# A change to a kernel

A Trainium2 kernel in raw Bass. Each change is traced through the code before it is run; then its result is given, and at the end why.

## The inputs

From the reference program:

~~~python
D_MODEL = 1024
BATCH = 1
SEQ = 512
DEPTH = 2
CHUNK = 64
Q_BLOCK = 128
EPS = 1e-6
ML_HEADS = 4
ML_HD = 256
ML_W = ML_HEADS * ML_HD
ML_CONV = 4
GLA_HEADS = 4
GLA_DK = 64
GLA_DV = 128
GLA_WK = GLA_HEADS * GLA_DK
GLA_W = GLA_HEADS * GLA_DV
GLA_RANK = 16
GLA_TAU = 16.0
DSA_HEADS = 4
DSA_HD = 128
DSA_W = DSA_HEADS * DSA_HD
IDX_HEADS = 8
IDX_DIM = 64
TOPK_MAX = 256
REL_BUCKETS = 32
REL_MAX_DIST = 128
D_MIX = ML_W + GLA_W + DSA_W
COLUMN_LAYOUT = (
    ('ml_q', ML_W), ('ml_k', ML_W), ('ml_v', ML_W), ('ml_o', ML_W), ('ml_z', ML_W),
    ('ml_i', ML_HEADS), ('ml_f', ML_HEADS),
    ('gla_q', GLA_WK), ('gla_k', GLA_WK), ('gla_v', GLA_W), ('gla_a', GLA_RANK), ('gla_r', GLA_W),
    ('dsa_q', DSA_W), ('dsa_k', DSA_W), ('dsa_v', DSA_W), ('dsa_z', DSA_W),
    ('idx_q', IDX_HEADS * IDX_DIM), ('idx_k', IDX_DIM), ('idx_w', IDX_HEADS),
)
N_IN = sum(width for _, width in COLUMN_LAYOUT)
DEPTH_2 = 1
RWKV_HEAD_DIM = 64
DECAY_LORA = 64
N_DIR = 2
def setup_inputs(seed=0):
    out = dict(first_inputs(seed))
    for name, value in second_inputs(seed + 1).items():
        if name != "x":
            out[name + "_2"] = value
    return out
def setup_inputs(seed=0):
    import zlib
    import numpy as np
    out = dict(_drawn_inputs(seed))
    spreads = {}
    factors = {'ml_conv_b': 6.492,
     'ml_b_i': 64.0,
     'ml_norm_g': 3.843,
     'gla_b_a': 8.0,
     'gla_norm_g': 6.122,
     'dsa_q_g': 8.0,
     'dsa_k_g': 8.0,
     'rel_bias': 5.349,
     'rwkv_w2_2': 22.35,
     'rwkv_a2_2': 8.0,
     'rwkv_k_k_2': 16.924,
     'rwkv_k_a_2': 3.056,
     'rwkv_ln_w_2': 15.224,
     'rwkv_ln_b_2': 64.0,
     'da_lq2_2': 3.403,
     'da_lk2_2': 6.97,
     'da_subln_w_2': 12.445,
     'norm_ple_2': 200.0,
     'da_lq1_2': 3.726,
     'da_lk1_2': 3.182,
     'norm_ffn_2': 3.507,
     'rwkv_r_k_2': 3.645}
    for name, (base, spread) in spreads.items():
        noise = np.random.default_rng([zlib.crc32(name.encode()), seed]).standard_normal(out[name].shape)
        drawn = base * np.exp(spread * noise) if base else spread * noise
        out[name] = jnp.asarray(drawn.astype(out[name].dtype))
    for name, factor in factors.items():
        out[name] = (out[name] * factor).astype(out[name].dtype)
    return out
~~~

## The kernel

This version passes the check below. Parts that the changes do not touch are left out, as marked.

~~~python
from contextlib import ExitStack, contextmanager
import math
import concourse.bass as bass
from concourse import mybir
F32 = mybir.dt.float32
F32R = mybir.dt.float32r
ALU = mybir.AluOpType
ACT = mybir.ActivationFunctionType
AX_X = mybir.AxisListType.X
P = 128
S = 512
T = S // P
D = 1024
KD = D // P
# ... lines 15 to 21 left out
NRAW = 3
NSPLIT = 2
WORK, ARENA = 30, 50
NB = 8
EPS = 1e-6
ML_H, ML_T = 4, 8
GLA_H = 4
# ... lines 29 to 56 left out
DONE = object()
# ... lines 58 to 60 left out
        self.eng, self.sem, self.n = eng, sem, 0
# ... lines 62 to 81 left out
class Side:
    def __init__(self, names, tensor=None, scalar=None, vector=None):
        self.names, self.tensor, self.scalar, self.vector = names, tensor, scalar, vector
def together(*sides):
    def run(engine):
        def program(eng, sem):
            left = [(side.tensor, side.scalar, side.vector)[engine](eng, sem) for side in sides]
            while left:
                left = [p for p in left if next(p, DONE) is not DONE]
                yield
        return program
    return Side([n for side in sides for n in side.names], run(0), run(1), run(2))
def turns(n):
    for _ in range(n):
        yield
def later(side, granules):
    def shift(program, n):
        def shifted(eng, sem):
            yield from turns(n)
# ... lines 101 to 107 stand in the diff
        jobs += unit["jobs"]
        for n in range(unit["granules"]):
            unit_of.append((u, n))
            inner = sum(1 for a, b in unit_of if b < units[a]["granules"] - 1)
            done_at.append(("jobs", len(jobs)) if n == unit["granules"] - 1 else ("inner", inner))
    assert len(unit_of) == len(weights)
    bank, before, last_in = [], [], {}
    for u in units:
        for n, _ in enumerate(u["jobs"]):
            b = u["in"][n] if "in" in u else len(bank) % u.get("banks", banks)
            before.append(last_in.get(b))
            bank.append(b)
            last_in[b] = len(bank) - 1
    total = list(weights) + list(ahead)
    to_split = len(weights) + (NSPLIT if ahead else 0)
    loaded, split = (0, 0) if begun is None else (NRAW, begun_split)
    def raw_of(g):
        return (g + (begun or 0)) % NRAW
    def split_of(g):
        return (g + (begun or 0)) % NSPLIT
    def loads_of(g):
        return 16 * ((g - loaded) // NRAW + 1)
    def of(eng, upto):
        return sum(1 for job in jobs[:upto] if job.get(eng))
    side = side or Side([], *[(lambda eng, sem: iter(())) for _ in range(3)])
    loads = norm or ()
    with stage(nc, *side.names, *(arrivals.names if arrivals else ()), "loaded", "xn_ready", "mm_ready", "tile_free", "granule_used", "act_evac", "dve_evac", "dve_own", "high_ready", "low_ready", "x_high", "late", "stored",
               "x_low", "constants_set", *[f"raw{i}_loaded" for i in range(NRAW)], *[f"arrived{k}" for k in range(len(arrive))]) as (block, sem):
# ... lines 136 to 139 left out
        def _(sp):
            for k, (dst, src) in enumerate(arrive):
# ... lines 142 to 144 left out
            for g, src in enumerate(total):
                if g < loaded or (arrive and g == 0):
                    continue
                if g - NRAW >= split:
                    sp.wait_ge(sem["low_ready"], 2 * (g - NRAW + 1 - split))
                for at, (name, value), dst, extra in late:
                    if at == g:
                        sp.wait_ge(sem[name], value)
                        sp.dma_start(dst, extra).then_inc(sem["late"], 16)
# ... lines 154 to 156 left out
            for name, value, dst, src in stores:
                sp.wait_ge(sem[name], value)
                sp.dma_start(dst, src).then_inc(sem["stored"], 16)
            if stores:
                sp.wait_ge(sem["stored"], 16 * len(stores))
            if late:
                sp.wait_ge(sem["late"], 16 * len(late))
# ... lines 164 to 167 left out
        def _(pe):
            g = 0
            beside = side.tensor(pe, sem)
            for u, unit in enumerate(units):
                for n in range(unit["granules"]):
# ... lines 173 to 184 left out
                    for at, (i, k) in enumerate(order):
# ... lines 186 to 196 left out
                        if all_first and u + n + i + k == 0:
                            pe.wait_ge(sem["x_low"], len(splits))
# ... lines 199 to 220 left out
        def _(act):
            def high(g):
                if g >= loaded:
                    act.wait_ge(sem[f"raw{raw_of(g)}_loaded"], loads_of(g))
                act.activation(m.wh[:, split_of(g), :], m.raw[:, raw_of(g), :], ACT.Copy).then_inc(sem["high_ready"], 1)
            beside = side.scalar(act, sem)
            held_at = {g - 1: program(act, sem) for g, program in held}
            if arrivals:
                lead = arrivals.scalar(act, sem)
                next(lead)
                high(0)
                next(lead)
                high(1)
                next(lead)
            for n, (x, h, l) in enumerate(splits[0:4] if scaled else ()):
                act.wait_ge(sem["xn_ready"], n + 1)
                act.activation(h, x, ACT.Copy).then_inc(sem["x_high"], 1)
            for g in range(split, 0 if arrivals else min(NSPLIT, len(weights))):
                high(g)
            if constants:
                act.wait_ge(sem["constants_set"], len(constants))
            for n, (x, h, l) in enumerate(splits):
                if scaled and n < 4:
                    continue
                if scaled:
                    act.wait_ge(sem["xn_ready"], min(n + 1, KD))
                act.activation(h, x, ACT.Copy).then_inc(sem["x_high"], 1)
            for g, (u, n) in enumerate(unit_of):
                next(beside, DONE)
                if n == units[u]["granules"] - 1:
                    for i, job in enumerate(units[u]["jobs"]):
                        if job.get("act"):
                            j = units[u]["first"] + i
                            act.wait_ge(sem["mm_ready"], j + 1)
                            job["act"](act, job["out"](m.ps[:, bank[j], :])).then_inc(sem["act_evac"], 1)
                if g in held_at:
                    next(held_at[g])
                if g + NSPLIT < to_split:
                    wait_used(act, g)
                    high(g + NSPLIT)
                if g in held_at:
                    next(held_at[g], DONE)
            for _ in beside:
                pass
        @block.gpsimd
        def _(pool):
            for dst, value in constants:
                pool.memset(dst, value).then_inc(sem["constants_set"], 1)
            for g in range(split, to_split):
                if g >= NSPLIT:
                    wait_used(pool, g - NSPLIT)
                pool.wait_ge(sem["high_ready"], g + 1 - split)
# ... lines 273 to 278 stand in the diff
            if arrivals:
                for _ in arrivals.vector(dve, sem):
                    pass
            beside = side.vector(dve, sem)
            if scaled:
                by, rstd, program = scaled
                lead = program(dve, sem)
                for n, (x, h, l) in enumerate(splits):
                    if n >= 4:
                        dve.wait_ge(sem["x_low"], n - 3)
                    dve.scalar_tensor_tensor(out=x, in0=m.xT[:, n, :], scalar=by[:, n:n + 1], in1=rstd,
                                             op0=ALU.mult, op1=ALU.mult).then_inc(sem["xn_ready"], 1)
                    if n:
                        x, h, l = splits[n - 1]
                        dve.wait_ge(sem["x_high"], n)
                        dve.tensor_tensor(l, x, h.bitcast(F32), ALU.subtract).then_inc(sem["x_low"], 1)
                    next(lead, DONE)
                x, h, l = splits[-1]
                dve.wait_ge(sem["x_high"], len(splits))
# ... lines 298 to 300 left out
            for n, (x, h, l) in enumerate(() if scaled else splits):
                dve.wait_ge(sem["x_high"], n + 1)
                dve.tensor_tensor(l, x, h.bitcast(F32), ALU.subtract).then_inc(sem["x_low"], 1)
            for u, n in unit_of:
                if n == units[u]["granules"] - 1:
                    for i, job in enumerate(units[u]["jobs"]):
                        j = units[u]["first"] + i
                        if job.get("dve"):
                            if job.get("act"):
                                dve.wait_ge(sem["act_evac"], of("act", j + 1))
# ... lines 311 to 316 stand in the diff
def feature_job(src, col, width=P, kt=4, kw=256, **evac):
    def ops(n, wh, wl):
        wh, wl = (w.rearrange("p (k n) -> p k n", n=kw)[:, :, col:col + width] for w in (wh, wl))
        return [(n * kt + k, [(wh[:, k, :], src.high(n * kt + k)), (wl[:, k, :], src.high(n * kt + k)),
                              (wh[:, k, :], src.low(n * kt + k))]) for k in range(kt)]
    return dict(ops=ops, out=(lambda ps: ps[0:width, :]), **evac)
def token_job(src, t, col=0, width=256, kt=4, kw=256, **evac):
    ts = slice(t * P, (t + 1) * P)
# ... lines 325 to 331 left out
def copy_to(dst, scale=None):
    if scale is None:
        return dict(act=lambda e, ps: e.activation(dst, ps, ACT.Copy))
    return dict(act=lambda e, ps: e.activation(dst, ps, ACT.Copy, scale=scale))
# ... lines 336 to 349 left out
def head_norms(nc, m, items, width, post, rs, eps=None):
    with stage(nc, "sq_ready", "sum_ready", "log_ready", "rstd_ready", "tile_done", "dve_own") as (block, sem):
        g = len(items[0])
        @block.scalar
        def _(act):
            for i, tiles in enumerate(items):
                if i >= 2:
                    act.wait_ge(sem["sum_ready"], i - 1)
                for n, x in enumerate(tiles):
                    act.activation(m.tmp[:, (i % 2) * 2 + n, :], x, ACT.Square).then_inc(sem["sq_ready"], 1)
            for i in range(len(items)):
                act.wait_ge(sem["sum_ready"], i + 1)
                act.activation(rs[:, i, :], m.ps[:, i % 8, :], ACT.Ln, bias=m.eps if eps is None else eps, scale=1.0 / width).then_inc(sem["log_ready"], 1)
            act.wait_ge(sem["log_ready"], len(items))
            for i in range(len(items)):
                act.activation(rs[:, i, :], rs[:, i, :], ACT.Exp, scale=-0.5).then_inc(sem["rstd_ready"], 1)
# ... lines 366 to 379 left out
def norm_side(m, name, items, width, post, squares, rs, bank, starts, ready, order):
# ... lines 381 to 394 left out
    def scalar(act, sem):
        turn = 0
        for i in range(len(items) + 1):
# ... lines 398 to 407 left out
            if i:
                act.wait_ge(sem[total], i)
                act.activation(rs[i - 1], m.ps[:, bank, :], ACT.Ln, bias=m.eps, scale=1.0 / width).then_inc(sem[log], 1)
            if i < len(items):
                for n in range(g):
                    act.activation(squares[:, (i * g + n) % 2, :], items[i][n], ACT.Square).then_inc(sem[sq], 1)
        act.wait_ge(sem[log], len(items))
        for n, i in enumerate(order):
            if n and n % 4 == 0:
                yield
            act.activation(rs[i], rs[i], ACT.Exp, scale=-0.5).then_inc(sem[rstd], 1)
# ... lines 419 to 430 left out
def split_side(name, items):
    high, low = f"{name}_high", f"{name}_low"
    def scalar(act, sem):
        turn = 0
        for turn_at, ready, x, h, l in items:
# ... lines 436 to 440 left out
            act.activation(h, x, ACT.Copy).then_inc(sem[high], 1)
# ... lines 442 to 451 left out
    return Side([high, low], lambda pe, sem: iter(()), scalar, vector)
def arrival_sides(m, name, bank, gain, xn, squares):
    done, high, low, sq, added, total, log, rstd = (f"{name}_{n}" for n in ("xn", "high", "low", "sq", "added", "sum", "log", "rstd"))
    pairs = KD // 2
    def lead_scalar(act, sem):
        def squared(k):
            act.wait_ge(sem[f"arrived{k + 1}"], 16)
            act.activation(squares[:, k, :], m.xT[:, k, :], ACT.Square).then_inc(sem[sq], 1)
        def to_high(k):
            act.wait_ge(sem[done], k + 1)
            act.activation(m.x.high(k), xn[:, k, :], ACT.Copy).then_inc(sem[high], 1)
# ... lines 463 to 475 left out
    def lead_vector(dve, sem):
        dve.wait_ge(sem["arrived0"], 16)
        def by_gain(k):
            dve.wait_ge(sem[f"arrived{k + 1}"], 16)
            dve.tensor_scalar(xn[:, k, :], m.xT[:, k, :], gain[:, k:k + 1], None, ALU.mult).then_inc(sem[done], 1)
# ... lines 481 to 492 left out
    def tensor(pe, sem):
        yield from turns(4)
        pe.wait_ge(sem["arrived9"], 16)
        pe.wait_ge(sem[added], KD - 1)
        pe.matmul(m.ps[:, bank, :], m.ones, squares[:, 0, :], start=True, stop=True).then_inc(sem[total], 1)
    def scalar(act, sem):
        yield from turns(2)
        act.wait_ge(sem[total], 1)
        act.activation(m.tmp[:, 0, :], m.ps[:, bank, :], ACT.Ln, bias=m.eps, scale=1.0 / D).then_inc(sem[log], 1)
        act.wait_ge(sem[log], 1)
        act.activation(m.tmp[:, 1, :], m.tmp[:, 0, :], ACT.Exp, scale=-0.5).then_inc(sem[rstd], 1)
    nothing = lambda eng, sem: iter(())
    return Side([], nothing, lead_scalar, lead_vector), Side([done, high, low, sq, added, total, log, rstd], tensor, scalar, nothing)
def renormalise_side(m, name, gain, xn, at, inner, jobs):
    done, high, low = (f"{name}_{n}" for n in ("again", "again_high", "again_low"))
    def scalar(act, sem):
        yield from turns(at + 3)
        for k in range(KD):
# ... lines 511 to 517 left out
            act.activation(m.x.high(k), xn[:, k, :], ACT.Copy).then_inc(sem[high], 1)
        yield
    def vector(dve, sem):
        yield from turns(at + 2)
        dve.wait_ge(sem[name + "_rstd"], 1)
        dve.wait_ge(sem[name + "_low"], KD)
# ... lines 524 to 534 left out
    return Side([done, high, low], lambda pe, sem: iter(()), scalar, vector)
def scaled_side(m, name, bank, ends, counts, gain, xn, keep=None, loads=0):
    sq, taken, pair, total, log, rstd, done, high, low = (f"{name}_{n}" for n in ("sq", "taken", "pair", "sum", "log", "rstd", "xn", "high", "low"))
    acc, two = m.rs[:, 1, :], (m.tmp[:, 2, :], m.tmp[:, 3, :])
    pairs = KD // 2
    def tensor(pe, sem):
        yield from turns(2 * ends[-1] + 4)
        pe.wait_ge(sem[taken], pairs)
        pe.matmul(m.ps[:, bank, :], m.ones, acc, start=True, stop=True).then_inc(sem[total], 1)
    def scalar(act, sem):
        turn = 0
        for u in range(pairs):
# ... lines 547 to 551 left out
            for k in range(2):
                act.wait_ge(sem["dve_evac"], counts[u] - 1 + k)
                act.activation(two[k], m.xT[:, 2 * u + k, :], ACT.Square).then_inc(sem[sq], 1)
            for k in range(2 * u, 2 * u + 2):
                act.wait_ge(sem[done], k + 1)
                act.activation(m.x.high(k), xn[:, k % 4, :], ACT.Copy).then_inc(sem[high], 1)
        yield
        act.wait_ge(sem[total], 1)
        act.activation(m.tmp[:, 0, :], m.ps[:, bank, :], ACT.Ln, bias=m.eps, scale=1.0 / D).then_inc(sem[log], 1)
        act.wait_ge(sem[log], 1)
        act.activation(m.tmp[:, 1, :] if keep is None else keep, m.tmp[:, 0, :], ACT.Exp, scale=-0.5).then_inc(sem[rstd], 1)
        yield
    def vector(dve, sem):
        turn = 0
        for u in range(pairs):
# ... lines 567 to 570 left out
            if loads and u == 0:
                dve.wait_ge(sem["late"], 16 * loads)
            if u >= 2:
                dve.wait_ge(sem[low], 2 * u - 2)
            for k in range(2 * u, 2 * u + 2):
                dve.tensor_scalar(xn[:, k % 4, :], m.xT[:, k, :], gain[:, k:k + 1], None, ALU.mult).then_inc(sem[done], 1)
            dve.wait_ge(sem[sq], 2 * u + 2)
            if u == 0:
                dve.tensor_tensor(acc, two[0], two[1], ALU.add).then_inc(sem[taken], 1)
            else:
                dve.wait_ge(sem[taken], u)
                dve.tensor_tensor(two[0], two[0], two[1], ALU.add).then_inc(sem[pair], 1)
                dve.wait_ge(sem[pair], u)
                dve.tensor_tensor(acc, acc, two[0], ALU.add).then_inc(sem[taken], 1)
            for k in range(2 * u, 2 * u + 2):
                dve.wait_ge(sem[high], k + 1)
                dve.tensor_tensor(m.x.low(k), xn[:, k % 4, :], m.x.high(k).bitcast(F32), ALU.subtract).then_inc(sem[low], 1)
        yield
        dve.wait_ge(sem[rstd], 1)
        if loads:
            dve.wait_ge(sem["late"], 16 * (loads + 1))
        yield
# ... lines 593 to 599 stand in the diff
        pe.matmul(m.ps[:, bank, :], m.ones, acc, start=True, stop=False)
        for k in range(2):
            pe.wait_ge(sem["fin_sq"], KD - 1 + k)
            ins = pe.matmul(m.ps[:, bank, :], m.ones, two[k], start=False, stop=(k == 1))
        ins.then_inc(sem["fin_sum"], 1)
    def scalar(act, sem):
        turn = 0
        for u in range(pairs):
# ... lines 608 to 626 stand in the diff
        turn = 0
        for u in range(pairs):
            while turn < ends[u]:
                yield
                turn += 1
            for f in range(2 * u, 2 * u + 2):
                dve.wait_ge(sem["sigmoid_ready"], f + 1)
                if f == 0:
                    dve.wait_ge(sem["act_evac"], act_jobs)
# ... lines 636 to 641 stand in the diff
                    dve.tensor_tensor(acc, two[0], two[1], ALU.add).then_inc(sem["fin_taken"], 1)
                else:
                    dve.wait_ge(sem["fin_taken"], u)
                    own.op(dve.tensor_tensor(two[0], two[0], two[1], ALU.add))
# ... lines 646 to 658 stand in the diff
    def conv(dve, ps, own):
        own.op(dve.tensor_scalar(acc, ps, cw[:, 48 + i:49 + i], cb[:, i:i + 1], ALU.mult, ALU.add))
        for back in range(1, 4):
            own.wait()
            c = cw[:, (3 - back) * 16 + i:(3 - back) * 16 + i + 1]
            ins = dve.scalar_tensor_tensor(out=acc[:, back:S], in0=ps[:, 0:S - back], scalar=c, in1=acc[:, back:S],
                                           op0=ALU.mult, op1=ALU.add)
            if back < 3:
# ... lines 667 to 669 left out
def distance_bias_side(m, banks, vec, loads):
    bucket, rel, flip, halves = m.bias_bucket, m.bias_rel, m.bias_flip, m.rs[0:4, 1:3, 0:320]
    def tensor(pe, sem):
        yield from turns(6)
        pe.wait_ge(sem["late"], 16 * loads)
        for a in range(2):
            ins = pe.matmul(m.ps[0:4, banks[a], 0:320], rel, bucket[:, a, :], start=True, stop=True)
        ins.then_inc(sem["vec_ready"], 1)
        yield from turns(30)
        pe.wait_ge(sem["late"], 16 * (loads + 1 + DSA_H))
        pe.wait_ge(sem["relu_ready"], (T - 1) * IDX_H)
        for h in range(DSA_H):
            if h >= 2:
                pe.wait_ge(sem["flipped"], h - 1)
            pe.matmul(m.ps[:, banks[h % 2], :], flip, m.bias_toep[:, h, :], start=True, stop=True).then_inc(sem["flip_ready"], 1)
            if h == 1:
                yield from turns(2)
    def scalar(act, sem):
        yield
        act.wait_ge(sem["late"], 16 * loads)
        yield from turns(3)
        act.wait_ge(sem["vec_ready"], 1)
        for a in range(2):
            act.activation(halves[:, a, :], m.ps[0:4, banks[a], 0:320], ACT.Copy).then_inc(sem["vec_copied"], 1)
        yield from turns(15)
        for h in range(DSA_H):
            act.wait_ge(sem["flip_ready"], h + 1)
            act.activation(m.bias_toep[:, h, :], m.ps[:, banks[h % 2], :], ACT.Copy).then_inc(sem["flipped"], 1)
# ... lines 698 to 702 left out
    for h in range(DSA_H):
        src = bass.AP(tensor=flat.tensor, offset=flat.offset + h * 640, ap=[[1, P], [1, S]])
        bounce.append((9, ("late", 16 * (loads + 1)), m.bias_toep[:, h, :], src))
    return Side(["vec_ready", "vec_copied", "flip_ready", "flipped"], tensor, scalar, lambda dve, sem: iter(())), bounce
def mlstm_rows(m):
    return (m.rows[0:ML_H, n, :] for n in range(6))
def mlstm_gates(m, bank, jobs_before_qk, dve_base=0):
# ... lines 710 to 736 left out
    def scalar(act, sem):
# ... lines 738 to 740 left out
        own.op(act.activation(lf, ab, ACT.Exp, scale=-1.0))
        own.wait()
        act.activation(lf, lf, ACT.Ln, bias=1.0).then_inc(sem["log_ready"], 1)
        yield from turns(4)
        act.wait_ge(sem["u_ready"], 1)
        own.op(act.activation(em, em, ACT.Exp, scale=-1.0))
# ... lines 747 to 762 left out
def mlstm_last(m, bank, start):
    den, em, scale = m.ps[0:ML_H, 5, :], m.rows[0:ML_H, 1, :], m.rs[0:ML_H, 2, :]
# ... lines 765 to 778 left out
    return Side(["last_own", "den_ready"], tensor, lambda act, sem: iter(()), vector)
def mlstm_side(m, after, act_jobs, dve_jobs, flips=0):
# ... lines 781 to 829 left out
    def scalar(act, sem):
        yield from turns(after)
        def numerators(h):
            act.wait_ge(sem["ml_num_done"], T * (h + 1))
            act.activation(m.yT[:, 2 * h:2 * h + 2, :], m.ps[:, 3:5, :], ACT.Copy).then_inc(sem["ml_num_copied"], 1)
        for n, (h, j) in enumerate(steps):
            act.wait_ge(sem["ml_arg_ready"], n + 1)
            a = m.tmp[:, n % 2, 0:S - j * P]
            act.activation(a, a, ACT.Exp, scale=-1.0).then_inc(sem["ml_exp_ready"], 1)
# ... lines 839 to 887 left out
def mlstm_norm(m, bank, start):
# ... lines 889 to 906 left out
    def scalar(act, sem):
        yield from turns(start)
        for h in range(ML_H):
# ... lines 910 to 912 left out
            for e in range(2):
                act.activation(m.ml_squares[:, e, :], m.yT[:, 2 * h + e, :], ACT.Square).then_inc(sem["ml_sq"], 1)
            yield from turns(2)
        act.wait_ge(sem["ml_total"], 1)
        act.activation(rstd, rstd, ACT.Ln).then_inc(sem["ml_log"], 1)
        act.wait_ge(sem["ml_log"], 1)
        act.activation(rstd, rstd, ACT.Exp, scale=-0.5).then_inc(sem["ml_rstd"], 1)
# ... lines 920 to 935 left out
def gla_side(m, banks, qkv_jobs, act_jobs):
# ... lines 937 to 943 left out
    def tensor(pe, sem):
# ... lines 945 to 950 left out
        for i in range(2):
            pe.wait_ge(sem["scaled"], 2 * i + 2)
# ... lines 953 to 979 left out
        pe.wait_ge(sem["scaled"], 4)
# ... lines 981 to 1010 left out
    def vector(dve, sem):
# ... lines 1012 to 1026 left out
        for i in range(2):
# ... lines 1028 to 1030 left out
            dve.scalar_tensor_tensor(out=q[:, i, :], in0=q[:, i, :], scalar=64 ** -0.5, in1=eq[:, i, :],
                                     op0=ALU.mult, op1=ALU.mult).then_inc(sem["scaled"], 1)
            dve.tensor_tensor(k[:, i, :], k[:, i, :], ek[:, i, :], ALU.mult).then_inc(sem["scaled"], 1)
# ... lines 1034 to 1064 left out
    def scalar(act, sem):
# ... lines 1066 to 1071 left out
        for i in range(2):
            act.activation(ek[:, i, :], ek[:, i, :], ACT.Ln, bias=1.0).then_inc(sem["gla_log_ready"], 1)
        yield
        for i in range(2):
            act.wait_ge(sem["gla_cum_ready"], i + 1)
            act.activation(ek[:, i, :], eq[:, i, :], ACT.Exp, scale=-1.0 / 16).then_inc(sem["gla_exp_ready"], 1)
            act.wait_ge(sem["gla_exp_ready"], 2 * i + 1)
            act.activation(eq[:, i, :], eq[:, i, :], ACT.Exp, scale=1.0 / 16).then_inc(sem["gla_exp_ready"], 1)
        yield
        for i in range(2):
            act.wait_ge(sem["gla_tr_ready"], i + 1)
            act.activation(ktok[:, i, :], AB[i], ACT.Copy).then_inc(sem["copied"], 1)
        yield from turns(6)
        act.wait_ge(sem["read_done"], NCH - 1)
        for h in range(GLA_H):
            act.activation(z[:, h % 2, :] if h < 2 else ek[:, h % 2, :], o[h], ACT.Square).then_inc(sem["gla_sq"], 1)
        yield
        for h in range(GLA_H):
# ... lines 1090 to 1092 left out
            act.activation(m.gla_rs[:, h, :], AB[h % 2], ACT.Ln, bias=m.eps, scale=1.0 / 128).then_inc(sem["gla_log"], 1)
        yield
        act.wait_ge(sem["gla_log"], GLA_H)
        for h in range(GLA_H):
            act.activation(m.gla_rs[:, h, :], m.gla_rs[:, h, :], ACT.Exp, scale=-0.5).then_inc(sem["gla_rstd"], 1)
# ... lines 1098 to 1102 left out
DSA_AT, GLA_AT = 12, 32
# ... lines 1104 to 1115 left out
def index_side(m, banks, turn_bank, start, base=0, constants_in=0):
# ... lines 1117 to 1119 left out
    def tensor(pe, sem):
        yield from turns(2 * start + 1)
        if constants_in:
            pe.wait_ge(sem["late"], 16 * constants_in)
# ... lines 1124 to 1136 left out
    def scalar(act, sem):
        yield from turns(start)
        for n, (t, h) in enumerate(steps):
# ... lines 1140 to 1142 left out
            act.activation(m.tmp[:, n % 4, 0:(t + 1) * P], m.ps[:, banks[n % R], 0:(t + 1) * P], ACT.Relu).then_inc(sem["relu_ready"], 1)
# ... lines 1144 to 1172 left out
def topk_side(m):
# ... lines 1174 to 1194 left out
    return Side(["topk_own"], lambda pe, sem: iter(()), lambda act, sem: iter(()), vector)
def dsa_side(m, banks):
    q, k, v, off = m.dsa_q, m.dsa_k, m.dsa_v, m.dsa_off
    sbank, tbank, obank = (m.ps[:, b, :] for b in banks)
    scale = 128 ** -0.5
# ... lines 1200 to 1267 left out
    def scalar(act, sem):
        for g in range(N + 3):
# ... lines 1270 to 1279 left out
            if 0 <= n:
# ... lines 1281 to 1285 left out
                act.activation(m.probT[:, 0:t + 1, t * P:(t + 1) * P], src, ACT.Copy).then_inc(sem["tr_copied"], 1)
# ... lines 1287 to 1309 left out
def rwkv_keys_side(m, banks, base=0):
    kk, k, v = m.rw_kk, m.rw_u[:, 4:8, :], m.rw_u[:, 8:12, :]
    two20 = 2.0 ** 20
    square = m.rw_kds
    temps, first = m.rw_first_temps, m.rw_first
    kds = (m.rw_kds[:, 0, :], m.rw_kd1)
    def vector(dve, sem):
# ... lines 1317 to 1334 left out
        for i in range(4):
            dve.wait_ge(sem["keys_sum"], i + 1)
            dve.tensor_scalar(m.tmp[:, i, :], m.ps[:, banks[i], :], 1e-24, None, ALU.max).then_inc(sem["clamped"], 1)
        yield
        for i in range(4):
            dve.wait_ge(sem["inv_ready"], i + 1)
            dve.tensor_tensor(kk[:, i, :], kk[:, i, :], m.tmp[:, i, :], ALU.mult).then_inc(sem["keys_done"], 1)
# ... lines 1342 to 1368 left out
    def scalar(act, sem):
# ... lines 1370 to 1374 left out
        for n in range(4):
            act.wait_ge(sem["lora_ready"], n + 1)
            act.activation(temps[n % 2][n // 2], m.ps[:, banks[n], :], ACT.Sigmoid,
                           bias=m.c2(("w0", "a0")[n // 2], 8)[:, 4 * (n % 2):4 * (n % 2) + 1]).then_inc(sem["first_sig_ready"], 1)
        yield from turns(3)
        for i in range(4):
            act.wait_ge(sem["kk0_ready"], i + 1)
            act.activation(square[:, i, :], kk[:, i, :], ACT.Square).then_inc(sem["keys_sq"], 1)
        yield from turns(2)
        for i in range(4):
            act.wait_ge(sem["clamped"], i + 1)
            act.activation(m.tmp[:, i, :], m.tmp[:, i, :], ACT.Ln, scale=two20).then_inc(sem["keys_log"], 1)
        act.wait_ge(sem["keys_log"], 4)
        for i in range(4):
            act.activation(m.tmp[:, i, :], m.tmp[:, i, :], ACT.Exp, scale=-0.5, bias=m.ten_ln2).then_inc(sem["inv_ready"], 1)
# ... lines 1390 to 1434 left out
class Way:
    def __init__(self, m, d):
        self.d, self.bank = d, 4 * d
# ... lines 1438 to 1459 left out
    def MbT_bet(self, p, hh, t):
        first = (8 * self.d + 4) * S + 256 * hh + 64 * turn_of(t)
        apart = (8 * self.d + 6) * S + P * t + 64 * hh - first
# ... lines 1463 to 1485 left out
def rwkv_stage(nc, m, ahead):
# ... lines 1487 to 1494 left out
    with stage(nc, "dve_own", "pool_own", "lora_ready", "turn_ready", "sig_ready", "gs_ready", "s_ready", "yi_ready", "yi_taken",
# ... lines 1496 to 1505 left out
        def _(pe):
# ... lines 1507 to 1589 left out
            def beside(i, slot):
# ... lines 1591 to 1710 left out
        def _(act):
            def sigmoids(i, x):
                for w, src in zip(ways, (m.ps[:, 2, :], m.ps[:, 7, :])):
                    act.wait_ge(sem["lora_ready"], 4 * (i - 1) + 2 * x + w.d + 1)
                    act.activation((w.sg, w.a)[x], src, ACT.Sigmoid,
                                   bias=m.c2(("w0", "a0")[x], 8)[:, 4 * w.d + i:4 * w.d + i + 1]).then_inc(sem["sig_ready"], 1)
# ... lines 1717 to 1739 left out
            def beside(i, slot):
# ... lines 1741 to 1849 left out
        def _(dve):
# ... lines 1851 to 1876 left out
            def beside(i, slot):
# ... lines 1878 to 1883 left out
                late = {(0, 1): (2, 0), (0, 2): (2, 1), (0, 4): (2, 2), (0, 7): (2, 3), (1, 0): (3, 0), (1, 7): (3, 1), (1, 8): (3, 2),
# ... lines 1885 to 1951 left out
def rwkv_finish_side(m, bank):
# ... lines 1953 to 2001 left out
    def scalar(act, sem):
# ... lines 2003 to 2005 left out
        for i in range(4):
            act.wait_ge(sem["d_ready"], i + 1)
            act.activation(work[:, i, :], y[:, i, :], ACT.Square).then_inc(sem["y_sq"], 1)
        yield
        for i in range(4):
            act.wait_ge(sem["var_ready"], i + 1)
            act.activation(m.tmp[:, i, :], m.ps[:, bank + i, :], ACT.Ln, scale=1.0 / 64, bias=m.gn_eps).then_inc(sem["var_log"], 1)
        act.wait_ge(sem["var_log"], 4)
        for i in range(4):
            act.activation(m.tmp[:, i, :], m.tmp[:, i, :], ACT.Exp, scale=-0.5).then_inc(sem["y_rstd"], 1)
# ... lines 2016 to 2064 left out
def diff_side(m, banks, qk_jobs):
    q, k, v = m.da_q, m.da_k, m.da_v
    scale = 64 ** -0.5
    nlam, gain = m.cols[:, 13:14], m.cols[:, 27:28]
# ... lines 2069 to 2074 left out
    def tensor(pe, sem):
        yield from turns(2 * ROPE_AT + 1)
        pe.wait_ge(sem["act_evac"], qk_jobs)
        pe.wait_ge(sem["late"], 48)
# ... lines 2079 to 2091 left out
        for g in range(END):
# ... lines 2093 to 2110 left out
            if n >= 0 and steps[n][1] == T - 1:
                pe.wait_ge(sem["head_sq"], steps[n][0] + 1)
                pe.matmul(obank, m.ones, m.tmp[:, 2, :], start=True, stop=True).then_inc(sem["head_sum"], 1)
# ... lines 2114 to 2122 left out
    def scalar(act, sem):
        yield from turns(ROPE_AT + 1)
        act.wait_ge(sem["lam_sum"], 1)
        act.activation(m.cols[:, 10:12], tbank[:, 0:2], ACT.Exp).then_inc(sem["lam_exp"], 1)
        yield from turns(DIFF_AT - ROPE_AT - 1)
        for g in range(END):
# ... lines 2129 to 2137 left out
            if 0 <= n < N:
# ... lines 2139 to 2142 left out
                act.activation(m.probT[:, :, t * P:(t + 1) * P], by_tile(tbank), ACT.Copy).then_inc(sem["tr_copied"], 1)
            n = g - 3
            if 0 <= n < N and steps[n][1] == T - 1:
                h = steps[n][0]
                act.wait_ge(sem["o_taken"], h + 1)
                act.activation(m.tmp[:, 2, :], m.da_y[:, h, :], ACT.Square).then_inc(sem["head_sq"], 1)
            n = g - 4
            if n >= 0 and steps[n][1] == T - 1:
                h = steps[n][0]
                act.wait_ge(sem["head_sum"], h + 1)
                act.activation(m.da_rstd[h], obank, ACT.Ln, bias=m.sub_eps, scale=1.0 / 128).then_inc(sem["head_log"], 1)
                act.wait_ge(sem["head_log"], h + 1)
                act.activation(m.da_rstd[h], m.da_rstd[h], ACT.Exp, scale=-0.5).then_inc(sem["head_rstd"], 1)
# ... lines 2156 to 2242 left out
def build(nc, w_first, w_second, small1, small2, consts, rel, xT, pT, vec_scratch, out, tap=None):
    m = Memory()
    STAGES[0] = 0
    with ExitStack() as ctx:
        def sb(name, shape):
            return ctx.enter_context(nc.sbuf_tensor(name, shape, F32))
        m.xT = sb("xT_sb", [P, KD, S])
# ... lines 2250 to 2256 left out
        two = "p (g a) n -> p g (a n)"
# ... lines 2258 to 2269 left out
        m.tmp = sb("tmp", [P, 4, S])
        rs_at = nc.sbuf_base
        rs = sb("rs", [P, 3, S])
        m.rs = rs
        m.cols = sb("cols", [P, 32])
# ... lines 2275 to 2277 left out
        m.eps, m.gn_eps, m.sub_eps, m.ten_ln2 = (scal[:, n:n + 1] for n in range(4))
        m.ps = ctx.enter_context(nc.psum_tensor("ps", [P, 8, S], F32))
# ... lines 2280 to 2358 left out
        def first_products(layer):
            units = features(m.x, lambda i: m.idx_q[:, i, :], 4, copy_to)
# ... lines 2361 to 2368 left out
            weights = w1(layer, 34, 2) + w1(layer, 36, 1)[0:1] + w1(layer, 8, 2) + w1(layer, 0, 8) + w1(layer, 10, 2)
# ... lines 2370 to 2379 left out
        def second_and_next(layer, begun, after, weights_after, gain, xn, loads, side_after, keep=None, ahead=()):
# ... lines 2381 to 2413 left out
            if keep is None:
                late = [(at, ("low_ready", 2), *loads[0]), (end - 8, ("gla_out", GLA_H), *loads[1])]
            else:
                late = [(at, ("low_ready", 2), *loads[0]), (end - 8, ("gla_out", GLA_H), *loads[1]), (end + 4, ("mm_ready", jobs + KD), *loads[2])]
# ... lines 2418 to 2421 left out
            product_stage(nc, m, second_weights(layer) + weights_after, both + after, banks=4, begun=begun, late=late, ahead=ahead,
                          side=together(mlstm_last(m, 6, start=DSA_AT), topk_side(m), dsa_norms(m, 7, start=2, q_jobs=0),
# ... lines 2424 to 2440 left out
        units, weights = first_products(0)
        arrivals, first_sum = arrival_sides(m, "next", 7, m.c1("norm_g", 8), m.normed, arena[:, 0:8, :])
        again = renormalise_side(m, "next", m.c1("norm_g", 8), m.normed, 0, 2, 4)
        product_stage(nc, m, weights, units, side=together(first_sum, again, distances, first_sides(constants_in=len(bias_in)),
                                    mlstm_side(m, granules(units), count(units, "act"), count(units, "dve"), flips=DSA_H)), banks=4, ahead=second_weights(0)[:NRAW],
                      norm=[small_in[0][1]], arrive=[small_in[0][0]] + [(m.xT[:, k, :], xT[k, :, :]) for k in range(KD)] + ones, arrivals=arrivals, constants=scalars,
                      late=[(3, ("low_ready", 2), *load) for load in bias_in] + bounce)
        begun = len(weights)
        for layer in range(DEPTH - 1):
            units, weights = first_products(layer + 1)
            begun = second_and_next(layer, begun, units, weights, m.c1("norm_g", 8), m.normed, small_in[layer + 1], first_sides,
                                    ahead=second_weights(layer + 1)[:NRAW])
# ... lines 2453 to 2477 left out
        cols = features(m.x, lambda i: arena[:, i, :], 8, copy_to) + tokens(m.x, m.da_v, 1)
# ... lines 2479 to 2484 left out
        outs = features(m.merged, lambda i: m.xT[:, i, :], 8, add_to)
# ... lines 2486 to 2491 left out
        to_ffn = scaled_side(m, "ffn", 7, [outs_at + 2 * n + 1 for n in range(4)], [gated_jobs - KD + 2 * n + 2 for n in range(4)],
                             m.c2("norm_ffn", 8), arena[:, 38:42, :])
        rstd = m.tmp[:, 1, :]
# ... lines 2495 to 2505 left out
        for half in range(2):
            ups = features(m.x, lambda i: i, 16, relu2)
            downs = [unit(feature_job(m.hidden, 0, kt=8, kw=P, **add_to(m.xT[:, f, :]))) for f in range(KD)]
            downs[0]["needs"] = lambda tile, first=gated_jobs + half * (16 + KD): ("dve_evac", first + tile + 1)
# ... lines 2510 to 2512 left out
        ffn_end, ffn_jobs = start + granules(ffn), gated_jobs + count(ffn, "dve")
        downs_at = ffn_end - 2 * KD
        to_ple = scaled_side(m, "ple", 7, [downs_at + 4 * n + 3 for n in range(4)], [ffn_jobs - KD + 2 * n + 2 for n in range(4)],
                             m.c2("norm_ple", 8), arena[:, 44:48, :])
        to_pp = split_side("pp", [(downs_at + 1, [("late", 80), ("dve_evac", ffn_jobs - KD)], m.p[:, k, :], m.pp.high(k), m.pp.low(k)) for k in range(2)])
        def scaled_to(dst):
            return dict(dve=lambda e, ps, own: e.tensor_tensor(dst, ps, rstd, ALU.mult))
        projected = [unit(*[feature_job(m.pp, P * j, kt=2, kw=512, **copy_to(m.embedding[:, f + j, :])) for j in range(4)], granules=1) for f in (0, 4)]
        projected[0]["needs"] = lambda tile: ("pp_low", tile + 1)
# ... lines 2522 to 2532 stand in the diff
        early = arena[:, 38:42, :]
        beside, finish = rwkv_finish_side(m, 4)
# ... lines 2535 to 2541 stand in the diff
    a = {n: np.asarray(v) for n, v in inputs.items()}
    f32 = np.float32
    def columns(w, cols):
        out = np.zeros((D, 256), f32)
        for at, lo, hi in cols:
            out[:, at:at + hi - lo] = w[:, lo:hi]
        return out.reshape(KD, P, 256).transpose(1, 0, 2).reshape(P, SLOT)
    def wide(w, lo):
        both = w[:, lo:lo + 512].reshape(KD, P, 512).transpose(1, 0, 2).reshape(P, 2 * SLOT)
# ... lines 2551 to 2563 left out
    for layer in range(DEPTH):
# ... lines 2565 to 2571 left out
        packed = np.zeros((D, P), f32)
        for at, name, n in ((0, "ik", 64), (64, "f", 4), (68, "ga", 16), (84, "iw", 8), (96, "i", 4)):
            packed[:, at:at + n] = w[:, o[name]:o[name] + n]
        packed = packed.reshape(KD, P, P).transpose(1, 0, 2).reshape(P, GRAN)
# ... lines 2576 to 2629 left out
def constants():
# ... lines 2631 to 2684 left out
~~~

## The check

Each version is built for the chip and then run in the instruction-level simulator with its race detector on. The run must end, and the outputs must be finite and agree with the reference within bounds. A version can fail by a data race, a semaphore race, a deadlock, NaN or inf, wrong values, a read of memory that it has not written, or a refusal by the build. The simulator fills memory that was never written with NaN and refuses most reads of bytes that still belong to an earlier tile.

## Change 1, to the kernel above

~~~diff
--- before.py
+++ after.py
@@ -101,7 +101,7 @@
             yield from program(eng, sem)
         return shifted
     return Side(side.names, shift(side.tensor, 2 * granules), shift(side.scalar, granules), shift(side.vector, granules))
-def product_stage(nc, m, weights, units, splits=(), all_first=False, side=None, banks=NB, norm=None, begun=None, begun_split=NSPLIT, ahead=(), late=(), held=(), stores=(), scaled=None, arrive=(), arrivals=None, constants=()):
+def product_stage(nc, m, weights, units, splits=(), all_first=False, side=None, banks=NB, norm=None, begun=None, begun_split=NSPLIT, ahead=(), late=(), held=(), stores=(), scaled=None, arrive=(), arrivals=None, constants=(), last_pool=None):
     jobs, done_at, unit_of = [], [], []
     for u, unit in enumerate(units):
         unit["first"] = len(jobs)
@@ -273,6 +273,8 @@
                 for part in (slice(0, GRAN // 2), slice(GRAN // 2, GRAN)):
                     pool.tensor_tensor(m.wl[:, split_of(g), part], m.raw[:, raw_of(g), part], m.wh[:, split_of(g), part].bitcast(F32),
                                        ALU.subtract).then_inc(sem["low_ready"], 1)
+            if last_pool:
+                last_pool(pool, sem)
         @block.vector
         def _(dve):
             own = Chain(dve, sem["dve_own"])
@@ -311,6 +313,8 @@
                             else:
                                 dve.wait_ge(sem["mm_ready"], j + 1)
                             job["dve"](dve, job["out"](m.ps[:, bank[j], :]), own).then_inc(sem["dve_evac"], 1)
+                        if units[u].get("between") and i == 0:
+                            next(beside, DONE)
                 next(beside, DONE)
             for _ in beside:
                 pass
@@ -593,7 +597,7 @@
     return Side([sq, taken, pair, total, log, rstd, done, high, low], tensor, scalar, vector)
 def embed_side(m, bank, ends, counts, act_jobs, gain, dst):
     acc, two = m.rs[:, 1, :], (m.tmp[:, 2, :], m.tmp[:, 3, :])
-    pairs = KD // 2
+    pairs, apart = KD // 2, (0, 1)
     def tensor(pe, sem):
         yield from turns(2 * ends[-1] + 2)
         pe.wait_ge(sem["fin_taken"], pairs - 1)
@@ -608,19 +612,33 @@
             while turn < ends[u] + 1:
                 yield
                 turn += 1
-            for k in range(2):
+            def sigmoid(k):
                 act.wait_ge(sem["dve_evac"], counts[u] - 1 + k)
                 f = 2 * u + k
                 act.activation(m.gates[:, f, :], m.gates[:, f, :], ACT.Sigmoid).then_inc(sem["sigmoid_ready"], 1)
+            def square(k):
+                act.wait_ge(sem["embedded"], 2 * u + k + 1)
+                act.activation(two[k], m.xT[:, 2 * u + k, :], ACT.Square).then_inc(sem["fin_sq"], 1)
+            sigmoid(0)
+            if u == pairs - 1:
+                act.wait_ge(sem["fin_taken"], u)
+                square(0)
+                sigmoid(1)
+                act.activation(m.cols[:, 0:1], m.eps, ACT.Sqrt).then_inc(sem["table_in"], 1)
+                square(1)
+                continue
+            sigmoid(1)
             if u:
                 act.wait_ge(sem["fin_taken"], u)
-            for k in range(2):
-                act.wait_ge(sem["embedded"], 2 * u + k + 1)
-                act.activation(two[k], m.xT[:, 2 * u + k, :], ACT.Square).then_inc(sem["fin_sq"], 1)
+            square(0)
+            square(1)
+            for k in range(2 * u, 2 * u + 2):
+                if k in apart:
+                    act.activation(dst[:, k, :], m.xT[:, k, :], ACT.Copy, scale=gain[:, k:k + 1]).then_inc(sem["gained"], 1)
         act.wait_ge(sem["fin_sum"], 1)
-        act.activation(m.tmp[:, 0, :], m.ps[:, bank, :], ACT.Ln, bias=m.eps, scale=1.0 / D).then_inc(sem["fin_log"], 1)
-        act.wait_ge(sem["fin_log"], 1)
-        act.activation(m.rs[:, 2, :], m.tmp[:, 0, :], ACT.Exp, scale=-0.5).then_inc(sem["fin_rstd"], 1)
+        act.activation(m.tmp[:, 0, :], m.ps[:, bank, :], ACT.Sqrt, bias=m.eps, scale=1.0 / D).then_inc(sem["fin_root"], 1)
+        act.wait_ge(sem["fin_rstd"], 1)
+        act.activation(m.ps[:, bank, :], m.rs[:, 2, :], ACT.Copy).then_inc(sem["fin_copied"], 1)
         yield
     def vector(dve, sem):
         own = Chain(dve, sem["embed_own"])
@@ -636,6 +654,8 @@
                 own.op(dve.tensor_tensor(m.gates[:, f, :], m.gates[:, f, :], m.embedding[:, f, :], ALU.mult))
                 own.wait()
                 dve.tensor_tensor(m.xT[:, f, :], m.xT[:, f, :], m.gates[:, f, :], ALU.add).then_inc(sem["embedded"], 1)
+                if f == KD - 2:
+                    yield
             if u < pairs - 1:
                 dve.wait_ge(sem["fin_sq"], 2 * u + 2)
                 if u == 0:
@@ -646,13 +666,24 @@
                     own.wait()
                     dve.tensor_tensor(acc, acc, two[0], ALU.add).then_inc(sem["fin_taken"], 1)
         dve.wait_ge(sem["embedded"], KD)
+        dve.wait_ge(sem["fin_root"], 1)
+        dve.reciprocal(m.rs[:, 2, :], m.tmp[:, 0, :]).then_inc(sem["fin_rstd"], 1)
         dve.wait_ge(sem["fin_rstd"], 1)
-        for k in range(KD):
-            dve.scalar_tensor_tensor(out=dst[:, k, :], in0=m.xT[:, k, :], scalar=gain[:, k:k + 1], in1=m.rs[:, 2, :],
+        rest = [k for k in range(KD) if k not in apart]
+        for k in rest:
+            if k == rest[1]:
+                dve.wait_ge(sem["fin_copied"], 1)
+            dve.scalar_tensor_tensor(out=dst[:, k, :], in0=m.xT[:, k, :], scalar=gain[:, k:k + 1],
+                                     in1=m.rs[:, 2, :] if k == rest[0] else m.ps[:, bank, :],
                                      op0=ALU.mult, op1=ALU.mult).then_inc(sem["final"], 1)
         yield
-    return Side(["fin_taken", "fin_sq", "fin_sum", "fin_log", "fin_rstd", "sigmoid_ready", "embedded", "embed_own", "final"],
-                tensor, scalar, vector)
+    def gpsimd(pool, sem):
+        pool.wait_ge(sem["gained"], len(apart))
+        pool.wait_ge(sem["fin_rstd"], 1)
+        for k in apart:
+            pool.tensor_tensor(dst[:, k, :], dst[:, k, :], m.rs[:, 2, :], ALU.mult).then_inc(sem["final_apart"], 1)
+    return Side(["fin_taken", "fin_sq", "fin_sum", "fin_root", "fin_rstd", "fin_copied", "table_in", "gained", "sigmoid_ready", "embedded", "embed_own",
+                 "final", "final_apart"], tensor, scalar, vector), gpsimd
 def conv_silu(m, i):
     cw, cb = m.c1("conv_w", 64), m.c1("conv_b", 16)
     acc = m.ml_qk[:, i, :]
@@ -2522,11 +2553,12 @@
         ple = features(m.x, lambda i: m.gates[:, i, :], 8, scaled_to)
         ple[0]["needs"] = lambda tile: ("ple_low", tile + 1)
         ple[0]["by_tile"] = True
+        ple[3]["between"] = True
         for u in ffn + projected + ple:
             u["banks"] = 7
         ple_at = ffn_end + granules(projected)
         dst = arena[:, 8:16, :]
-        to_out = embed_side(m, 7, [ple_at + 2 * n + 1 for n in range(4)], [ffn_jobs + 2 * n + 2 for n in range(4)],
+        to_out, finish_out = embed_side(m, 7, [ple_at + 2 * n + 1 for n in range(4)], [ffn_jobs + 2 * n + 2 for n in range(4)],
                             count(mixing + ffn + projected, "act"), m.c2("norm_final", 8), dst)
         late = [(3, ("low_ready", 2), *load) for load in rope_in]
         late += [(start + 2, ("mm_ready", branches_done), m.p[:, i, :], pT[i, :, :]) for i in range(2)]
@@ -2535,7 +2567,11 @@
         product_stage(nc, m, w2(8, 22) + w2(30, 8) + w2(46, 8) + w2(38, 8) + w2(54, 8) + w2(66, 1) + w2(62, 4),
                       mixing + ffn + projected + ple, banks=4, late=late, begun=AHEAD_AT, begun_split=1,
                       splits=[(early[:, k % 4, :], m.x.high(k), m.x.low(k)) for k in range(KD)], scaled=(m.c2("norm_mix", 8), m.rstd_mix, finish),
-                      stores=[("final", k + 1, out[k, :, :], dst[:, k, :]) for k in range(KD)],
+                      stores=[("final", 1, out[2, :, :], dst[:, 2, :]), ("final", 2, out[3, :, :], dst[:, 3, :]),
+                              ("final_apart", 1, out[0, :, :], dst[:, 0, :]), ("final", 3, out[4, :, :], dst[:, 4, :]),
+                              ("final", 4, out[5, :, :], dst[:, 5, :]), ("final_apart", 2, out[1, :, :], dst[:, 1, :]),
+                              ("final", 5, out[6, :, :], dst[:, 6, :]), ("final", 6, out[7, :, :], dst[:, 7, :])],
+                      last_pool=finish_out,
                       side=together(beside, diff_side(m, (4, 5, 6, 7), qk_jobs=8), to_ffn, to_ple, to_pp, to_out))
 def lay_out(inputs):
     import numpy as np
~~~

### Trace

1. The diff, hunk by hunk.
- `product_stage` gains the argument `last_pool`.
- The GpSimd program calls `last_pool(pool, sem)` after its granule loop.
- The Vector loop takes an extra `next(beside, DONE)` after job 0 of a unit marked `between`.
- `embed_side`: `apart = (0, 1)`.
- Scalar side: the last pair runs sigmoid(0), square(0), sigmoid(1), a dummy `Sqrt` into `m.cols[:, 0:1]` (`table_in`), square(1). Pair 0 adds gained copies into `dst[:, 0:2]` (`gained`). Ln/Exp become `Sqrt` into `m.tmp[:, 0, :]` (`fin_root`). A copy of `m.rs[:, 2, :]` goes into PSUM bank 7 (`fin_copied`).
- Vector side: a `yield` after f = 6.
- Vector tail: `reciprocal` (`fin_rstd`), six tiles k = 2..7, `in1` from PSUM for k = 3..7. New GpSimd multiply for k = 0, 1 (`final_apart`). New semaphore names.
- `ple[3]["between"] = True`; `embed_side` returns two values.
- New `stores` list and `last_pool=finish_out`.

2. Numbers. KD = 8, pairs = 4. `features(..., 8, ...)` is left out; `ends[n] = ple_at + 2n + 1` and `counts[n] = ffn_jobs + 2n + 2` fit four units of two granules and two jobs each. `ple[3]` is the last unit, with granules ple_at+6 and ple_at+7 = `ends[3]`.

3. Does the `between` call shift the side programs? The `if` sits inside `if n == granules - 1`, so it fires once, in the stage's last granule. In the Vector side, the `next` at granule g runs the code that follows g yields, so pair u runs at the end of granule `ends[u]`, after both evacuations. For u = 3 the extra call comes after job 0 of granule `ends[3]`. The call at granule `ends[3] - 1` left `turn = ends[3]`, so the extra call runs f = 6 and stops at the new `yield`. Job 1 follows, then the regular call runs f = 7 and the tail. The other sides in `together` get one early turn at the very end, after their `ends`, which are all below `ple_at`. The Vector order is evac 6, embed 6, evac 7, embed 7, tail.

4. Can the last pair deadlock? Scalar order: sigmoid(0) waits `dve_evac` ≥ counts[3] − 1 = ffn_jobs + 7, which is evac 6. Vector then waits `sigmoid_ready` ≥ 7, given by that sigmoid. Scalar waits `fin_taken` ≥ 3, incremented at granule `ends[2]`, earlier in the Vector stream. square(0) waits `embedded` ≥ 7, which embed 6 gives, now ahead of evac 7. sigmoid(1) waits ffn_jobs + 8, evac 7, which waits only on `mm_ready` of the last job. The Scalar side runs pair 3 at turn `ends[3] + 1`, in the trailing `for _ in beside`, so no `high` call stands behind it. square(1) waits `embedded` ≥ 8, after `sigmoid_ready` 8. Every wait points backwards in the joint order.

5. The tail chain. TensorE waits `fin_taken` 3, then `fin_sq` ≥ 7 and ≥ 8 (`KD - 1 + k`); square(0) and square(1) still give counts 7 and 8 in that order. `fin_sum` → Scalar `Sqrt` → `fin_root` → `dve.reciprocal` → `fin_rstd` → Scalar copy → `fin_copied` → Vector at k = 3. No cycle. 1/sqrt(mean + eps) equals exp(−0.5·ln(mean + eps)). The Trainium skill, ScalarE: Activation LUTs, advises against the `Rsqrt` function and points to VectorE's reciprocal paired with `Sqrt`; both used here are of that kind.

6. Bank 7: is any access unordered? Matmuls end with `fin_sum`; the Sqrt read waits on it. The copy writes the bank after `act.wait_ge(sem["fin_rstd"], 1)`, which follows `fin_root`, the completion of the Sqrt read. Vector's k = 2 uses `m.rs[:, 2, :]` and touches no PSUM; k = 3 is `rest[1]` and waits `fin_copied`. The write is fp32, legal for ScalarE. Each `scalar_tensor_tensor` has at most one PSUM input, within the limit that the Trainium skill, PSUM — Partial Sum Buffer, sets for VectorE. `u["banks"] = 7` keeps jobs on banks 0..6. Closed by `fin_copied`.

7. `m.rs[:, 2, :]` is written by the reciprocal and read by three engines. Vector has `dve.wait_ge(sem["fin_rstd"], 1)` straight after, Scalar and GpSimd each wait on the same value. `m.tmp[:, 0, :]` held the Ln result before and holds the root now; the reader waits `fin_root`. The earlier reader of `tmp[:, 0]`, the Exp of `to_ple`, completed before the Vector evacuations that use `rstd`.

8. The gained copies, u = 0, k = 0, 1. They read `m.xT[:, k, :]` after square(1) waited `embedded` ≥ 2, and no later code writes those tiles. `gain[:, k:k + 1]` is a per-partition scale, which ACTIVATE accepts; a builder check on Copy with an AP scale is not among the printed lines. Is `dst = arena[:, 8:16, :]` free this early? The write to `arena[:, 8:10]` moves from the end of the stage to turn ple_at+2. The printed users are `arena[:, 0:8]` for `cols`, 38:42 and 44:48. The definitions of `m.embedding`, `m.gates`, `m.hidden`, `m.pp` and `m.x` are left out, so an alias cannot be checked. On the printed lines, the write follows `dve_evac` ≥ ffn_jobs + 2, so all ffn work has completed, and `act_evac` was awaited at f = 0 before `embedded` 1. In the passing version `dst[:, 0]` is written while `xT` tiles are still read, so `xT`, a tensor of its own, is no alias.

9. The dummy Sqrt writes `m.cols[:, 0:1]` from `m.eps`, set in the first stage's `constants=scalars`. Nothing waits on `table_in`, and no printed line reads column 0; the printed lines of `diff_side` use 10:12, 13:14 and 27:28. Its neighbours sigmoid(1) and square(1) touch `gates`, `xT` and `tmp`, other bytes. Earlier users of column 0 would be in left-out lines; the write comes after `embedded` ≥ 7, late in the stage. An increment with no waiter meets no wait.

10. GpSimd: operands `dst` and `m.rs` are SBUF, legal. It waits `gained` ≥ 2, the full count, and `fin_rstd`. The two instructions write different tiles, in place, each core on its own partitions. Vector writes only tiles 2..7 of `dst`. The granule loop before it waits on nothing from the tail.

11. Stores. `final` counts 1..6 for k = 2..7, from one engine whose queue the Trainium skill, PSUM — Partial Sum Buffer, gives as strict FIFO; the list maps 1→2, 2→3, 3→4, 4→5, 5→6, 6→7. `final_apart` 1→0, 2→1; a GpSimd instruction completes only when all cores are done, and each core takes the two in order. All eight tiles are stored once, and `16 * len(stores)` stays 128. The removed `fin_log` has no remaining user. The name list grows by four (13 against 9); the stage's total cannot be formed from the printed lines.

12. Weighing. No fault follows from the printed lines. The open points are an alias under `arena[:, 8:10]`, a user of `cols[:, 0]`, and a builder limit on semaphores or on the Copy scale. The riskiest traced access is the ScalarE write into bank 7 beside Vector's tail, closed by `dve.wait_ge(sem["fin_copied"], 1)`. The version is expected to pass.

Verdict before the run: it passes the check (chance of passing: 70 in 100).

### Result

The version passed the check. It also gave the right result on a Trainium2 chip.

## Why change 1 passed

A near version failed with a data race:

~~~text
PsumBankConflict: PSUM bank conflict (core 0): Activation READ(ps) and the earlier DVE READ(ps) both use PSUM bank 7, partitions 0-31, and nothing orders them: the earlier instruction is DVE instruction #1823 and engine Activation is only synchronized with DVE instructions through #1817.
[cut]
~~~

From that version to this one:

~~~diff
--- before.py
+++ after.py
@@ -639,5 +639,5 @@
         act.activation(m.tmp[:, 0, :], m.ps[:, bank, :], ACT.Sqrt, bias=m.eps, scale=1.0 / D).then_inc(sem["fin_root"], 1)
         act.wait_ge(sem["fin_rstd"], 1)
-        act.activation(m.rs[:, 2, :], m.ps[:, bank, :], ACT.Copy).then_inc(sem["fin_copied"], 1)
+        act.activation(m.ps[:, bank, :], m.rs[:, 2, :], ACT.Copy).then_inc(sem["fin_copied"], 1)
         yield
     def vector(dve, sem):
@@ -668,14 +668,17 @@
         dve.wait_ge(sem["embedded"], KD)
         dve.wait_ge(sem["fin_root"], 1)
-        dve.reciprocal(m.ps[:, bank, :], m.tmp[:, 0, :]).then_inc(sem["fin_rstd"], 1)
+        dve.reciprocal(m.rs[:, 2, :], m.tmp[:, 0, :]).then_inc(sem["fin_rstd"], 1)
         dve.wait_ge(sem["fin_rstd"], 1)
-        for k in range(KD):
-            if k not in apart:
-                dve.scalar_tensor_tensor(out=dst[:, k, :], in0=m.xT[:, k, :], scalar=gain[:, k:k + 1], in1=m.ps[:, bank, :],
-                                         op0=ALU.mult, op1=ALU.mult).then_inc(sem["final"], 1)
+        rest = [k for k in range(KD) if k not in apart]
+        for k in rest:
+            if k == rest[1]:
+                dve.wait_ge(sem["fin_copied"], 1)
+            dve.scalar_tensor_tensor(out=dst[:, k, :], in0=m.xT[:, k, :], scalar=gain[:, k:k + 1],
+                                     in1=m.rs[:, 2, :] if k == rest[0] else m.ps[:, bank, :],
+                                     op0=ALU.mult, op1=ALU.mult).then_inc(sem["final"], 1)
         yield
     def gpsimd(pool, sem):
         pool.wait_ge(sem["gained"], len(apart))
-        pool.wait_ge(sem["fin_copied"], 1)
+        pool.wait_ge(sem["fin_rstd"], 1)
         for k in apart:
             pool.tensor_tensor(dst[:, k, :], dst[:, k, :], m.rs[:, 2, :], ALU.mult).then_inc(sem["final_apart"], 1)
~~~

The weak place is PSUM bank 7 in the tail of `embed_side`, where ScalarE and VectorE both use one bank. The rule comes from the Trainium skill, PSUM — Partial Sum Buffer: two engines on one bank and quadrant at once raise a collision error, reads against reads included.

In the near version the reciprocal went into `m.ps[:, bank, :]`. After `fin_rstd`, ScalarE read the bank in `act.activation(m.rs[:, 2, :], m.ps[:, bank, :], ACT.Copy)` while VectorE read it in every `scalar_tensor_tensor`. Only GpSimd waited on `fin_copied`. The message reports exactly that: an Activation READ(ps) and a DVE READ(ps) on bank 7. #1817 is likely the reciprocal and #1823 likely a later tile's multiply. Message and skill page agree.

Here the reciprocal goes to SBUF, `m.rs[:, 2, :]`. Tile k = 2 reads that SBUF copy while ScalarE writes the bank. The line `if k == rest[1]: dve.wait_ge(sem["fin_copied"], 1)` holds tiles 3 to 7 until that write has completed. ScalarE's write itself follows `act.wait_ge(sem["fin_rstd"], 1)`, which lies behind its own `Sqrt` read through `fin_root`. GpSimd reads only SBUF and waits on `fin_rstd`. A version with only the `fin_copied` wait removed was not run.

The trace in hindsight. Step 6 decided it: bank 7 is closed by `fin_copied` at `rest[1]` = 3, the wait the near version lacked on VectorE. One detail of step 3 is false by one: `turn += 1` runs after the `yield`, so the call at granule `ends[3] - 1` left `turn` at `ends[3] - 1`, and the extra call itself raises it to `ends[3]` before it runs f = 6. The Vector order that step 3 derives still holds. Steps 2, 3 and 4 rested on the left-out `features`, so the unit shape of two granules and two jobs was inferred. Steps 8 and 9 rested on left-out definitions under `arena[:, 8:10]` and `m.cols[:, 0:1]`; step 11 left the semaphore total unformed. The pass settles these: the early write into `dst[:, 0:2]` met no live alias, the dummy `Sqrt` raced with no user, and the build accepted the four extra names (13 against 9) and the Copy with `scale=gain[:, k:k + 1]`.

To carry over. When a change stages a value in a PSUM bank for one engine while another engine also reads or writes that bank, list every access by bank and check that a semaphore orders each pair of engines, two reads included.
